# A change to a kernel

A Trainium2 kernel in raw Bass. Each change is traced through the code before it is run; then its result is given, and at the end why.

## The inputs

From the reference program:

~~~python
D_MODEL = 1024
BATCH = 1
SEQ = 512
DEPTH = 1
N_ATTN_HEADS = 8
HEAD_DIM = 64
ATTN_WIDTH = N_ATTN_HEADS * HEAD_DIM
DILATED_PATTERNS = ((128, 1), (512, 4), (2048, 16))
SPAN = 128
MAX_DILATION = 16
PAD_MULT = MAX_DILATION * SPAN
LRU_WIDTH = D_MODEL // 2
N_LRU_BLOCKS = 8
LRU_BLOCK = LRU_WIDTH // N_LRU_BLOCKS
CONV_WIDTH = 4
LRU_C = 8.0
MIX_WIDTH = ATTN_WIDTH + LRU_WIDTH
IN_WIDTH = 3 * ATTN_WIDTH + 2 * LRU_WIDTH
D_FF = 4 * D_MODEL
NORM_EPS = 1e-6
D_MIX = D_MODEL
GLA_WIDTH = D_MIX // 2
S5_WIDTH = D_MIX - GLA_WIDTH
GLA_HEADS = 4
GLA_DV = GLA_WIDTH // GLA_HEADS
GLA_DK = GLA_DV // 2
GLA_LOWRANK = 16
GLA_TAU = 16.0
GLA_CHUNK = 64
S5_CH = 16
S5_GROUPS = S5_WIDTH // S5_CH
S5_STATE = 64
DT_MIN = 1e-3
DT_MAX = 1e-1
N_EXPERTS = 32
TOP_K = 4
D_FF_2 = D_MODEL
SWIGLU_ALPHA = 1.702
SWIGLU_LIMIT = 7.0
MOE_BLOCK = 128
EPS = 1e-6
Q_COLS = GLA_HEADS * GLA_DK
K_COLS = GLA_HEADS * GLA_DK
V_COLS = GLA_WIDTH
G_COLS = GLA_WIDTH
A_COLS = GLA_LOWRANK
def setup_inputs(seed=0):
    out = dict(first_inputs(seed))
    for name, value in second_inputs(seed + 1).items():
        if name != "x":
            out[name + "_2"] = value
    return out
def setup_inputs(seed=0):
    import zlib
    import numpy as np
    out = dict(_drawn_inputs(seed))
    spreads = {}
    factors = {'b_rgate': 8.0,
     'b_igate': 4.831,
     'ffn_post_g_2': 5.256,
     'gla_norm_g_2': 3.123,
     's5_lambda_re_2': 8.0,
     's5_log_dt_2': 3.152,
     's5_b_re_2': 2.979,
     's5_b_im_2': 3.029,
     's5_c_re_2': 3.108,
     's5_c_im_2': 3.003,
     's5_glu_b_2': 8.0,
     'router_b_2': 3.352,
     'exp_b_gu_2': 8.0,
     'exp_b_down_2': 8.0}
    for name, (base, spread) in spreads.items():
        noise = np.random.default_rng([zlib.crc32(name.encode()), seed]).standard_normal(out[name].shape)
        drawn = base * np.exp(spread * noise) if base else spread * noise
        out[name] = __import__('jax').numpy.asarray(drawn.astype(out[name].dtype))
    for name, factor in factors.items():
        out[name] = (out[name] * factor).astype(out[name].dtype)
    return out
~~~

## The kernel

This version passes the check below. Parts that the changes do not touch are left out, as marked.

~~~python
import math
from contextlib import ExitStack
import numpy as np
import concourse.bass as bass
from concourse import mybir
F32 = mybir.dt.float32
F32R = mybir.dt.float32r
I32 = mybir.dt.int32
U32 = mybir.dt.uint32
ALU = mybir.AluOpType
ACT = mybir.ActivationFunctionType
AX = mybir.AxisListType
P = 128
T = 512
NT = T // P
D = 1024
KD = D // P
EPS = 1e-6
HALF = 512
FF = 4 * D
NF = FF // P
HEADS, DH = 8, 64
# ... lines 23 to 29 left out
GH, GDK, GDV, CH = 4, 64, 128, 64
NCH = T // CH
TAU = 16.0
SG, SC, SS = 32, 16, 64
NQ = SG // 2
SL = 8
SNC = T // SL
# ... lines 37 to 43 left out
NE, TOPK = 32, 4
# ... lines 45 to 69 left out
def bank_plan():
    turns, plan, count = [0] * 8, {}, [0]
    def give(key, bank=None):
# ... lines 73 to 80 left out
    def rows(*key):
# ... lines 82 to 85 left out
    keys = [(w, m) for w in ("q", "k", "v", "xr") for m in range(4)]
# ... lines 87 to 102 left out
    rows("wo", 1)
# ... lines 104 to 106 left out
    rows("f2")
    norm(3)
    count[0] = 0
    keys = [("u", m) for m in range(4)] + [("gq", m) for m in range(4)]
    keys += [("pg", s, n) for s in range(2) for n in range(2)]
# ... lines 112 to 121 stand in the diff
    rows("wo", 2)
    norm(4)
    for i in range(NT):
        give(("lg", i), 2 * i)
    give("rk", 1)
    give("first", 3)
    return plan
def weight_plan():
    def columns(name, c, last):
        return [(name, c, 0, None), (name, c, 1, last)]
    def rows(name, order, last):
# ... lines 133 to 143 left out
def program(nc, a, out):
# ... lines 145 to 148 left out
    with ExitStack() as ctx:
        def sb(name, shape, dt=F32):
            return ctx.enter_context(nc.sbuf_tensor(name, shape, dt))
        with ExitStack() as rounded:
# ... lines 153 to 155 left out
            actT = fr("actT", [P, KD, T])
# ... lines 157 to 161 left out
            fr("beside_bias", [P, HALF])
# ... lines 163 to 167 left out
        def scratch(name, shape, dt=F32):
            return nc.dram_tensor(name, shape, dt, kind="Internal").ap()
        sems = {}
        def S(name):
            if name not in sems:
                sems[name] = ctx.enter_context(nc.semaphore(name))
            return sems[name]
        inject_dram = scratch("s5_inject", (P, BLK))
# ... lines 176 to 182 stand in the diff
        plain = sb("plain", [P, 4 * PIECE + 2 * KD * T])
        plain_actT = plain[:, 4 * PIECE:4 * PIECE + KD * T].rearrange("p (k t) -> p k t", k=KD)
        scr = sb("scr", [P, SCR])
        ring = sb("ring", [P, 2 * PIECE])
        x_res = sb("x_res", [P, NT, D])
        ident = sb("ident", [P, P])
        ones = sb("ones", [P, P])
        masks = sb("masks", [P, 2, T])
# ... lines 191 to 193 left out
        step_f = sb("step_f", [P, SNC])
        chunk_go = sb("chunk_go", [P, T])
        before = sb("before", [P, P])
# ... lines 197 to 209 left out
        def view(at, *shape, of=scr):
            ap = of[:, at:at + math.prod(shape)]
            if len(shape) == 1:
                return ap
            names = "abcd"[:len(shape)]
            return ap.rearrange(f"p ({' '.join(names)}) -> p {' '.join(names)}",
                                **dict(zip(names, shape)))
# ... lines 217 to 238 left out
        early = (piece_no["ff_in", 0, 0], piece_no["w_in_2", 3, 0])
# ... lines 240 to 245 left out
        def r32(ap):
            return ap.bitcast(F32R)
# ... lines 248 to 254 left out
        par = view(10240, 3, NQ)
# ... lines 256 to 264 left out
        turn = view(16896, 3, NQ, SNC)
        mod_row = view(20480, HALF)
        silu_rep = view(21504, KD, 32)
        s5_d = sb("s5_d", [SC, SG])
        att_s, att_pt, att_row = view(0, 4, T), view(2048, 2, NT, P), view(3072, T)
        qT, kT, v = view(4096, 4, T), view(6144, 4, T), view(8192, NT, T)
        xr, gr, xc = view(10240, NL, T), view(12288, NL, T), view(14336, NL, T)
        lru_a, lru_u = view(16384, NL, T), view(18432, NL, T)
        hidT = view(4096, NF, T)
        diag = (view(20480, KD, P), view(8192, KD, P))
        def hid_part(k, low):
            if k < 4:
                return spare[:, (4 * low + k) * T:(4 * low + k + 1) * T]
            return actT[:, 4 * low + k % 4, :]
# ... lines 279 to 285 stand in the diff
        g_sT = plain_actT[:, 0:4, :]
# ... lines 287 to 299 stand in the diff
        junk4 = view(20480, D)
        mod_diag = (view(4096, KD, P), view(5120, KD, P))
        gain_row, shift_row = view(15872, D), view(16896, D)
        bias_gu, bias_dn = w_gate[:].rearrange("p a b c -> p (a b c)"), chunk_go[:]
        lg, mask = view(13312, NT, NE), view(13440, NT, NE)
# ... lines 305 to 328 left out
        ps = ctx.enter_context(nc.psum_tensor("ps", [P, 8, HALF], F32))
        bank_full = [S(f"bank_full{b}") for b in range(8)]
        bank_copied = [S(f"bank_copied{b}") for b in range(8)]
        def full(eng, key):
            b, turn_no = plan[key]
            eng.wait_ge(bank_full[b], turn_no + 1)
            return ps[:, b, :]
        def copied(eng, key):
            b, turn_no = plan[key]
            eng.wait_ge(bank_copied[b], turn_no + 1)
        def out_of(key, ins):
            ins.then_inc(bank_copied[plan[key][0]], 1)
# ... lines 341 to 344 left out
            def step(ins):
                n[0] += 1
                ins.then_inc(S(name), 1)
                eng.wait_ge(S(name), n[0])
# ... lines 349 to 363 left out
        def _(sp):
# ... lines 365 to 381 left out
            for dst, src in ((par, a["s5_par"]), (b_r, a["s5_b_re"]), (b_i, a["s5_b_im"]), (c_r, a["s5_c_re"]),
                             (c_i, a["s5_c_im"])):
                sp.dma_start(dst, src).then_inc(S("s5_small_in"), 16)
# ... lines 385 to 392 left out
            for dst, src in small:
                sp.dma_start(dst, src).then_inc(S("small_in"), 16)
# ... lines 395 to 404 left out
            for n in range(2, after_s5):
# ... lines 406 to 413 left out
                if n == piece_no["w_in_2", 0, 0]:
                    full(sp, ("f2", NT - 1, 1))
                    sp.wait_ge(S("inject_stored"), 16 * 2)
                    sp.dma_start(s5_in.rearrange("p q r n -> p (q r n)"), inject_dram).then_inc(S("inject_in"), 16)
            sp.wait_ge(S("ca_stored"), 16 * 4)
            sp.wait_ge(S("taps_stored"), 16 * 2 * SL)
            sp.wait_ge(S("s5_states"), 1)
            sp.dma_start(glu_w, a["s5_glu_w_2"][0].rearrange("(k p) n -> p k n", p=P)).then_inc(S("glu_in"), 16)
            sp.wait_ge(S("split_ready"), after_s5)
            sp.dma_start(s5_w[0], s5_dram[0]).then_inc(S("s5_in"), 16)
# ... lines 424 to 434 stand in the diff
                    sp.dma_start(bias_gu[rows].rearrange("e (b n) -> e b n", b=2),
                                 a["exp_b_gu_2"][0].rearrange("e (b q n) -> e b q n", b=2, q=2)[:, :, par_, :])\
                        .then_inc(S("bias_in"), 16)
                rows = slice(SS * par_, SS * par_ + NE)
                sp.dma_start(bias_dn[rows], a["exp_b_down_2"][0, :, par_ * HALF:(par_ + 1) * HALF])\
# ... lines 440 to 481 left out
        def _(pool):
# ... lines 483 to 500 left out
            nc.gpsimd.memset(chunk_go[:, ::CH], 0.0).then_inc(S("constants"), 1)
            def split_high(n):
                pool.wait_ge(S(f"piece_in{n % 2}"), 16 * (n // 2 + 1))
                used(pool, previous(n))
                three = lambda ap: ap.rearrange("p (a b) -> p a b", b=P)
                if n == BY_POOL[0]:
                    pool.wait_ge(S("split_high"), n)
                nc.gpsimd.tensor_tensor(three(r32(part(n, 0))), three(piece(n % 2)), over(ones[:], 1, PIECE // P), ALU.mult)\
                    .then_inc(S("split_high"), 1)
            def split_low(n):
                pool.wait_ge(S("split_high"), n + 1)
                if n == BY_POOL[0]:
                    pool.wait_ge(S("split_ready"), n)
                nc.gpsimd.tensor_tensor(r32(part(n, 1)), piece(n % 2), part(n, 0), ALU.subtract)\
                    .then_inc(S("split_ready"), 1)
# ... lines 516 to 529 left out
            pool.dma_start(inject_dram[:, 0:6 * HALF], view(18432, 6 * HALF)).then_inc(S("inject_stored"), 16)
            pool.dma_start(inject_dram[:, 6 * HALF:], view(12288, 2 * HALF)).then_inc(S("inject_stored"), 16)
            pool.wait_ge(S("taps_ready"), 1)
            pool.wait_ge(S("toeplitz_zero"), 16 * 2)
            for q8 in range(2):
                tz = s5_dram[q8][:, 0:PIECE].rearrange("p (g n) -> p g n", g=NQ)
                tp = taps[0:SC, q8].rearrange("p r q n -> p (r q) n")
                for j in range(SL):
                    pool.dma_start(tz[j * SC:(j + 1) * SC, :, j * SC:P], tp[:, :, 0:P - j * SC])\
                        .then_inc(S("taps_stored"), 16)
            pool.dma_start(slot_token.rearrange("(b s) o -> b (s o)", s=P),
# ... lines 541 to 547 stand in the diff
            pool.wait_ge(S("slots_cleared"), 32)
            def fill_slots(some):
                for n in some:
                    pool.indirect_dma_start(slot_token[:, :], bass.IndirectOffsetOnAxis(posi[:, n:n + 1], 0),
# ... lines 552 to 554 left out
            def gather(b):
                pool.wait_ge(S("idx_in"), 16 * b - 16)
                pool.wait_ge(S("xgT_full"), b)
                pool.sem_inc(S("gather_clear"), 1)
# ... lines 559 to 565 left out
            def choose_gate(b):
                if not (isinstance(b, int) and b == 0):
                    pool.wait_ge(S("sel_g_used"), b)
                pool.sem_inc(S("choose_clear"), 1)
                hot = onehot[:, :, bass.ds(b, 1)].broadcast_to([P, 2, P])
                nc.gpsimd.tensor_tensor(r32(sel_g[:]), over(ones[:], 1, 2), hot, ALU.mult).then_inc(S("sel_g_ready"), 1)
# ... lines 572 to 594 left out
            pool.sem_inc(S("pick_clear"), 1)
# ... lines 596 to 601 left out
        def _(act):
            step = stepper(act, "act_step")
            af = nc.scalar.activation
            def squares(s, i, dst, *ready):
# ... lines 606 to 609 left out
                af(dst, x_res[:, i, :], ACT.Square, accum_out=r).then_inc(S("norm_sum"), 1)
# ... lines 611 to 617 left out
            def norm_rows(s, i):
                act.wait_ge(S("norm_inv"), NT * (s - 1) + i + 1)
                dst = xn_row(s, i)
                if s == 1 and i >= 2:
                    act.wait_ge(S("norm_low"), i - 1)
                af(dst, x_res[:, i, :], ACT.Copy, scale=st[:, ST_SS + i:ST_SS + i + 1]).then_inc(S("xn_ready"), 1)
            def norm_high(s, i):
                y = xn_row(s, i).rearrange("p (k n) -> p k n", n=P)
                act.wait_ge(S("norm_out"), NT * (s - 1) + i + 1)
                af(r32(actT[:, :, i * P:(i + 1) * P]), y, ACT.Copy).then_inc(S("norm_high"), 1)
            def split_high(n):
                act.wait_ge(S(f"piece_in{n % 2}"), 16 * (n // 2 + 1))
                if n >= 2 and previous(n) is not None:
                    used(act, previous(n))
                if n == BY_POOL[1]:
                    act.wait_ge(S("split_high"), n)
                af(r32(part(n, 0)), piece(n % 2), ACT.Copy).then_inc(S("split_high"), 1)
# ... lines 635 to 653 left out
            af(s5_s[:, 0, :], par[:, 0, :], ACT.Exp).then_inc(S("s5_dt"), 1)
# ... lines 655 to 709 left out
            def rows_high(i):
                bank = full(act, ("at", i)).rearrange("p (m n) -> p m n", m=4)
                af(r32(actT[:, 0:4, i * P:(i + 1) * P]), bank, ACT.Copy).then_inc(S("at_high"), 1)
# ... lines 713 to 766 left out
            def hid_high(k):
# ... lines 768 to 774 left out
                af(r32(hid_part(k, 0)), hidT[:, k, :], ACT.Copy).then_inc(S("hid_high"), 1)
# ... lines 776 to 797 left out
            af(r32(wa_hl[:, 0]), w_a16[:], ACT.Copy).then_inc(S("a16_high"), 1)
# ... lines 799 to 807 left out
            split_high(early[1] + 3)
            act.wait_ge(S("u_stored"), 16 * 4)
            ud = u_dram.rearrange("(g h) (j c) -> j h g c", h=SC, j=SL)
            for j in range(SL):
                act.dma_start(s5_u[j * SC:(j + 1) * SC, :, :], ud[j]).then_inc(S("u_in"), 16)
            split_high(early[1] + 4)
            for m in range(2):
                out_of(("gq", m), af(gq[:, m, :], full(act, ("gq", m)), ACT.Copy, scale=GDK ** -0.5))
            for m in range(2):
# ... lines 817 to 845 stand in the diff
                    for hh in range(2):
                        c = ST_GR + 4 * i + 2 * par_ + hh
                        step(af(a16[:, 0:GDV], bank[:, hh * GDV:(hh + 1) * GDV], ACT.Square,
# ... lines 849 to 865 stand in the diff
            af(r32(router_hl[:, :, 0:NE]), router_w[:], ACT.Copy).then_inc(S("router_high"), 1)
            for n in range(BY_POOL[1], len(pieces)):
                split_high(n)
            last_key = lambda i, n: ("wo", 2, i, n)
# ... lines 870 to 885 left out
            def high_part(b, x):
# ... lines 887 to 890 left out
                af(r32(halves(o % SPLIT)[0]), raw(o % RAW), ACT.Copy).then_inc(S("high"), 1)
# ... lines 892 to 912 left out
            def outputs(b):
                act.wait_ge(S("piece_used"), idx(b + 1, 11) + 1)
                act.wait_ge(S("y_stored"), 16 * b + 16)
                af(y_row, ps[:, 4:6, :].rearrange("p n d -> p (n d)"), ACT.Copy).then_inc(S("y_copied"), 1)
# ... lines 917 to 939 left out
            act.sem_inc(S("y_stored"), 16)
# ... lines 941 to 953 left out
            af(y_row, ps[:, 4:6, :].rearrange("p n d -> p (n d)"), ACT.Copy).then_inc(S("y_copied"), 1)
            store(n_blocks - 1)
            act.wait_ge(S("gate_turned"), 1)
            af(gate_T, ps[:, 6, :], ACT.Copy).then_inc(S("gate_T"), 1)
# ... lines 958 to 964 left out
        def _(dve):
            step = stepper(dve, "dve_step")
            tt, ts, stt = nc.vector.tensor_tensor, nc.vector.tensor_scalar, nc.vector.scalar_tensor_tensor
            cp, scan = nc.vector.tensor_copy, nc.vector.tensor_tensor_scan
# ... lines 969 to 975 left out
            def norm_gain(s, i, gain, shift=None):
# ... lines 977 to 987 left out
                else:
                    dve.sem_inc(S("norm_out"), 1)
            def norm_low(s, i):
# ... lines 991 to 993 left out
                tt(r32(actL[:, :, tile]), y, actT[:, :, tile], ALU.subtract).then_inc(S("norm_low"), 1)
# ... lines 995 to 1002 left out
            def norm_low_last(i):
# ... lines 1004 to 1011 left out
                dve.sem_inc(S("norm_low"), 1)
            def split_low(n):
                dve.wait_ge(S("split_high"), n + 1)
                if n == BY_POOL[1]:
                    dve.wait_ge(S("split_ready"), n)
                tt(r32(part(n, 1)), piece(n % 2), part(n, 0), ALU.subtract).then_inc(S("split_ready"), 1)
# ... lines 1018 to 1193 left out
            def recurrence(m):
# ... lines 1195 to 1202 left out
                tt(r32(actL[:, 4 + m, :]), xc[:, m, :], actT[:, 4 + m, :], ALU.subtract).then_inc(S("rec_ready"), 1)
            mx, nmx = st[:, ST_MX:ST_MX + 8], st[:, ST_MX + 8:ST_MX + 16]
            rden = st[:, ST_RDEN:ST_RDEN + 8]
            def low_parts(name, i, count):
                tile, key = slice(i * P, (i + 1) * P), (name, i)
                dve.wait_ge(S(f"{name}_high"), count)
                bank = ps[:, plan[key][0], :].rearrange("p (m n) -> p m n", m=4)
                out_of(key, tt(r32(actL[:, 0:4, tile]), bank, actT[:, 0:4, tile], ALU.subtract))
# ... lines 1211 to 1233 left out
            def square(m):
# ... lines 1235 to 1239 left out
                stt(lru_u[:, m, :], lru_t, 1.0, lru_u[:, m, :], ALU.add, ALU.mult).then_inc(S("lru_square"), 1)
            dve.wait_ge(S("taps_stored"), 16 * 2 * SL)
# ... lines 1242 to 1262 left out
            def post(s, i, key, gain, done):
# ... lines 1264 to 1267 left out
                for n in range(2):
                    half = slice(n * HALF, (n + 1) * HALF)
# ... lines 1270 to 1273 left out
                tt(x_res[:, i, :], x_res[:, i, :], tmp.rearrange("p n d -> p (n d)"), ALU.add).then_inc(S(done), 1)
                dve.wait_ge(S(done), i + 1)
# ... lines 1276 to 1293 left out
            def hid_low(k):
                dve.wait_ge(S("hid_high"), k + 1)
                tt(r32(hid_part(k, 1)), hidT[:, k, :], hid_part(k, 0), ALU.subtract).then_inc(S("hid_split"), 1)
# ... lines 1297 to 1324 left out
            tt(r32(wa_hl[:, 1]), w_a16[:], wa_hl[:, 0], ALU.subtract).then_inc(S("a16_low"), 1)
            for n in range(3):
                split_low(early[1] + 2 + n)
            for s in range(2):
                for n in range(2):
                    out_of(("pg", s, n), cp(post_g[:, s, n * HALF:(n + 1) * HALF], full(dve, ("pg", s, n))))
            for q8 in range(2):
                for ri in range(2):
                    key = ("D", ri, q8)
                    out_of(key, cp(s5_x[ri][:, q8 * 8:(q8 + 1) * 8, :],
                                   full(dve, key).rearrange("p (q c) -> p q c", q=8)))
            split_low(early[1] + 5)
            for ri in range(2):
                for q8 in range(2):
# ... lines 1339 to 1345 stand in the diff
            step(tt(v0, v0, s5_tmp, ALU.add))
            step(tt(v1, x1, cos, ALU.mult))
            step(tt(s5_tmp, x0, sin, ALU.mult))
# ... lines 1349 to 1360 stand in the diff
                copied(dve, ("za", m))
# ... lines 1362 to 1371 stand in the diff
            step(tt(gq, gq, g_e, ALU.mult))
            step(tt(gk, gk, g_t, ALU.mult))
            dec = st[:, ST_DEC:ST_DEC + 2 * NCH]
# ... lines 1375 to 1386 stand in the diff
            for c in range(NCH - 1):
                for pair in range(2):
                    key = ("gd", pair, c % 2)
                    src = full(dve, key)[:, (c // 2) * GDV:(c // 2 + 1) * GDV]
                    if c == 0:
                        ins = cp(g_st[:, pair, 0, :], src)
                    else:
                        ins = stt(g_st[:, pair, c, :], g_st[:, pair, c - 1, :],
                                  dec[:, NCH * pair + c:NCH * pair + c + 1], src, ALU.mult, ALU.add)
                    if c >= NCH - 3:
                        out_of(key, ins)
# ... lines 1398 to 1400 left out
            for i in range(NT):
                copied(dve, ("og", i))
            og_h = og.rearrange("p i (h d) -> p (i h) d", h=GH)
            step(tt(og_h, og_h, over(gla_g[:], 1, NT * GH), ALU.mult))
            for i in range(NT):
# ... lines 1406 to 1423 stand in the diff
                copied(dve, ("glu", m))
                out_m = sig[:, m % 2, :]
                in_time = out_m.rearrange("p (j c) -> p j c", j=SL)
                step(tt(out_m, yT[:, m, :], out_m, ALU.mult))
# ... lines 1428 to 1433 stand in the diff
            dve.wait_ge(S("bias_high"), 1)
            for par_ in range(2):
                rows = slice(SS * par_ + NE, SS * (par_ + 1))
                ins = tt(r32(bias_hl[rows]), bias_gu[rows].rearrange("p (b n) -> p b n", b=2), bias_hl[rows], ALU.subtract)
            ins.then_inc(S("bias_low"), 1)
            dve.wait_ge(S("router_high"), 1)
            tt(r32(router_hl[:, :, NE:]), router_w[:], router_hl[:, :, 0:NE], ALU.subtract).then_inc(S("router_low"), 1)
            cp(tok_f, tok_id[:])
            cp(slots_f[:, 0:SNC], step_f[:])
            ts(slots_f[:, SNC:], step_f[:], float(SNC), None, ALU.add)
# ... lines 1444 to 1463 left out
            def low_part(b, x):
# ... lines 1465 to 1467 left out
                tt(r32(low), raw(o % RAW), high, ALU.subtract).then_inc(S("low"), 1)
# ... lines 1469 to 1478 left out
            tt(gate[:], top_v[:, :, 0:TOPK], over(top_v[:, :, 0], 2, TOPK), ALU.subtract).then_inc(S("top_diff"), 1)
# ... lines 1480 to 1505 left out
            dve.sem_inc(S("first_lists"), 1)
# ... lines 1507 to 1514 left out
            cp(posi[:], posf).then_inc(S("slots_known"), 1)
# ... lines 1516 to 1525 left out
            cp(blk_e[0:1, 63:64], ov_in[0:1, NE - 1:NE]).then_inc(S("blocks_known"), 1)
# ... lines 1527 to 1548 left out
            def up(b):
# ... lines 1550 to 1556 left out
                stt(h_row, sw_u, 1.0, sw_s, ALU.add, ALU.mult).then_inc(S("sw_done"), 1)
# ... lines 1558 to 1592 left out
            cp(gate_row[:, :, SS:SS + NE], gate_row[:, :, 0:NE]).then_inc(S("gate_rows"), 1)
# ... lines 1594 to 1612 left out
        def _(pe):
            mm = nc.tensor.matmul
            def take(key):
                b, turn_no = plan[key]
                if turn_no:
                    pe.wait_ge(bank_copied[b], turn_no)
                return ps[:, b, :]
            def done(key, ins):
                ins.then_inc(bank_full[plan[key][0]], 1)
# ... lines 1622 to 1639 left out
            def by_column(name, c, keys, tokens=False):
                banks = {}
# ... lines 1642 to 1678 left out
            def by_row(name, order, key, left, s, first_ready, ready, tiles=range(NT)):
                banks = {}
# ... lines 1681 to 1720 left out
            for n in range(8):
                bank = take(("s5b", n))
                for x in range(4):
                    q, ri = divmod(4 * n + x, 2)
# ... lines 1725 to 1727 left out
            for par_ in range(2):
                half = slice(SS * par_, SS * (par_ + 1))
# ... lines 1730 to 1748 left out
            def scores(n):
                i, h = head(n)
                half, keys_n = slice(DH * (h % 2), DH * (h % 2 + 1)), (i + 1) * P
# ... lines 1752 to 1775 left out
            def modulate(x, k):
# ... lines 1777 to 1784 left out
                if k == KD - 1:
                    pe.wait_ge(S("ada_used"), n + 1)
                    pe.sem_inc(bank_full[plan["ada", x][0]], 1)
# ... lines 1788 to 1835 left out
            pe.wait_ge(S("u_in"), 16 * SL)
            for q8 in range(2):
                for ri in range(2):
                    bank = take(("D", ri, q8))
                    for x in range(8):
                        for par_ in range(2):
                            q = 8 * q8 + x
                            half = slice(SS * par_, SS * (par_ + 1))
# ... lines 1844 to 1848 left out
            for k in range(KD):
                ins = three(bank[0:16, :], [r32(wa_hl[:, n, k, :]) for n in range(2)], [r32(x[:, k, :]) for x in (actT, actL)],
                            k == 0, k == KD - 1)
            done("a16", ins)
            copied(pe, "a16")
            for m in range(2):
                done(("za", m), mm(take(("za", m)), w_alpha[:, m * P:(m + 1) * P], a16[0:16, :], start=True, stop=True))
            by_column("w_in_2", 1, [("gv", i) for i in range(NT)], tokens=True)
            by_column("w_in_2", 2, [("og", i) for i in range(NT)], tokens=True)
            pe.wait_ge(S("gla_keys"), 1)
            for i in range(NT):
                bank = take(("ke", i))
# ... lines 1861 to 1937 stand in the diff
                    bank = take(("pm", s, n))
                    for k in range(4):
                        ins = mm(bank[:, k * P:(k + 1) * P], ones[:], mod_diag[s][:, 4 * n + k, :], start=True, stop=True)
                    done(("pm", s, n), ins)
            by_row("w_out_2", (0, 1), lambda i, n: ("wo", 2, i, n), act_k, 3, lambda i: copied(pe, ("gt", i)),
                   lambda i: pe.wait_ge(S("s5_out"), 4))
            transposes(4, NT - 2)
            for i in range(NT):
# ... lines 1946 to 1948 left out
                bank = take(("lg", i))
# ... lines 1950 to 2035 left out
            for i in range(NT):
                if bias_bank[i] == 4:
                    pe.wait_ge(S("y_copied"), n_blocks)
                for n in range(2):
                    rows = slice(SS * n, SS * n + NE)
# ... lines 2041 to 2052 left out
    step = np.broadcast_to(np.asarray(inputs["s5_log_dt_2"]).reshape(SG, 1), (SG, SS))
# ... lines 2054 to 2064 left out
        two = np.zeros((P, NL, P), w.dtype)
# ... lines 2066 to 2080 left out
~~~

## The check

Each version is built for the chip and then run in the instruction-level simulator with its race detector on. The run must end, and the outputs must be finite and agree with the reference within bounds. A version can fail by a data race, a semaphore race, a deadlock, NaN or inf, wrong values, a read of memory that it has not written, or a refusal by the build. The simulator fills memory that was never written with NaN and refuses most reads of bytes that still belong to an earlier tile.

## Change 1, to the kernel above

~~~diff
--- before.py
+++ after.py
@@ -112,10 +112,10 @@
     keys += [("D", ri, q8) for q8 in range(2) for ri in range(2)] + ["a16"]
     keys += [("za", m) for m in range(2)] + [("gv", i) for i in range(NT)] + [("og", i) for i in range(NT)]
     keys += [("ke", i) for i in range(NT)] + [("gs", h) for h in range(GH)]
-    keys += [("Y", par, q8) for q8 in range(2) for par in range(2)]
     keys += [("gd", pair, cp) for pair in range(2) for cp in range(2)]
-    keys += [("go", i, par) for i in range(NT) for par in range(2)] + [("gt", i) for i in range(NT)]
-    keys += [("glu", m) for m in range(4)]
+    keys += [("Y", 0), ("Y", 1), ("Y", 2), ("yt", 0), ("Y", 3), ("yt", 1), ("yt", 2)]
+    keys += [("go", 0, 0), ("go", 0, 1), ("yt", 3)] + [("go", i, par) for i in range(1, NT) for par in range(2)]
+    keys += [(name, n) for n in range(4) for name in ("glu", "gt")]
     keys += [("pm", s, n) for s in range(2) for n in range(2)]
     for key in keys:
         give(key)
@@ -176,7 +176,6 @@
         s5_dram = [scratch(f"s5_response{q8}", (P, BLK)) for q8 in range(2)]
         turn_dram = scratch("s5_turn", (P, 3 * NQ * SNC))
         u_dram = scratch("u_dram", (T, T))
-        y_dram = scratch("y_dram", (T, T))
         xs_dram = scratch("xs_dram", (T, D))
         slot_token = scratch("slot_token", (SLOTS, 1), I32)
         y_slots = scratch("y_slots", (SLOTS, D))
@@ -279,7 +278,7 @@
         def xn_row(s, i):
             return xn[:, i % 2, :] if s == 1 else xn_4[:, i, :]
         gq, gk, g_t, g_b, g_e = (view(4096 + 1024 * n, 2, T) for n in range(5))
-        g_end, g_endr, g_row = g_b, view(8192, NT, GH * GDK), view(6144, 2, T)
+        g_end, g_endr, g_row = g_b, view(8192, NT, GH * GDK), view(6144, NT, T)
         gv, og = view(9216, NT, T), view(11264, NT, T)
         g_st = view(13312, 2, NCH - 1, GDV)
         a16 = view(15360, T)
@@ -287,13 +286,14 @@
         uT = view(17920, 4, T)
         s5_u = view(15872, SG, SNC)
         s5_x = [view(17920 + 1024 * ri, NQ, SNC) for ri in range(2)]
-        s5_v = [view(13312 + 1024 * ri, NQ, SNC) for ri in range(2)]
+        s5_w0 = [view(13312 + 1024 * ri, NQ, SNC) for ri in range(2)]
+        s5_v = [view(2048 + 1024 * ri, NQ, SNC) for ri in range(2)]
         s5_in = view(9216, NQ, 2, P)
         s5_w = [ring[:], plain[:, 0:BLK]]
         glu_w = view(0, NG, HALF)
         s5_turn = view(0, 3, NQ, SNC)
         s5_tmp = view(19968, NQ, SNC)
-        s5_y = view(17920, SG, SNC)
+        s5_y = view(17920, 4, HALF)
         yT = view(15872, 4, T)
         sig = view(19968, 2, T)
         xs = view(8192, NT, D)
@@ -424,11 +424,9 @@
             sp.wait_ge(S("split_used"), used_count(after_s5 - 2))
             sp.dma_start(s5_w[1], s5_dram[1]).then_inc(S("s5_in_2"), 16)
             assert after_s5 % 2 == 0
-            full(sp, ("Y", 1, 0))
+            full(sp, ("Y", 1))
             load_piece(after_s5)
             load_piece(after_s5 + 1)
-            sp.wait_ge(S("y5_stored"), 16 * SL)
-            sp.dma_start(yT, y_dram.rearrange("(m p) n -> p m n", p=P)).then_inc(S("y5_in"), 16)
             for par_ in range(2):
                 for z in range(2):
                     rows = slice(SS * par_ + NE * z, SS * par_ + NE * (z + 1))
@@ -541,7 +539,7 @@
                            zero[0:MAX_BLOCKS + 1, 0:P].bitcast(I32)).then_inc(S("slots_cleared"), 16)
             pool.dma_start(y_slots[NE * P:, :].rearrange("(s b) (h d) -> s (b h) d", s=P, h=4),
                            over(zero[:], 1, 4 * (SLOTS // P - NE))).then_inc(S("slots_cleared"), 16)
-            full(pool, ("Y", 1, 1))
+            full(pool, ("Y", 3))
             for n in range(*BY_POOL):
                 split_high(n)
                 split_low(n)
@@ -817,29 +815,29 @@
                 out_of(("gq", 2 + m), af(gk[:, m, :], full(act, ("gq", 2 + m)), ACT.Copy))
             split_high(early[1] + 5)
             out_of("a16", af(a16[0:16, :], full(act, "a16")[0:16, :], ACT.Copy))
+            split_high(early[1] + 6)
             act.wait_ge(S("gla_abs"), 1)
             step(af(g_b, g_b, ACT.Exp, scale=-1.0))
             af(g_b, g_b, ACT.Ln, bias=1.0).then_inc(S("gla_log"), 1)
+            split_high(early[1] + 7)
             act.wait_ge(S("gla_cum"), 1)
             step(af(g_e, g_b, ACT.Exp, scale=-1.0 / TAU))
             af(g_t, g_b, ACT.Exp, scale=1.0 / TAU).then_inc(S("gla_exp"), 1)
-            split_high(early[1] + 6)
             for i in range(NT):
                 out_of(("gv", i), af(gv[:, i, :], full(act, ("gv", i)), ACT.Copy))
-            split_high(early[1] + 7)
             for i in range(NT):
                 out_of(("og", i), af(og[:, i, :], full(act, ("og", i)), ACT.Silu))
-            for q8 in range(2):
-                for par_ in range(2):
-                    bank = full(act, ("Y", par_, q8))
-                    dst = s5_y.rearrange("p (q r) c -> p q r c", r=2)[:, q8 * 8:(q8 + 1) * 8, par_, :]
-                    out_of(("Y", par_, q8), af(dst, bank.rearrange("p (q c) -> p q c", q=8), ACT.Copy))
-            for par_ in range(2):
-                for q8 in range(2):
-                    copied(act, ("Y", par_, q8))
-            yd = y_dram.rearrange("(g h) (j c) -> j h g c", h=SC, j=SL)
-            for j in range(SL):
-                act.dma_start(yd[j], s5_y[j * SC:(j + 1) * SC, :, :]).then_inc(S("y5_stored"), 16)
+            for m in range(4):
+                bank = full(act, ("Y", m))
+                out_of(("Y", m), af(s5_y[:, m, :].rearrange("p (j x h) -> p x j h", j=SL, h=SC),
+                                   bank.rearrange("p (x j h) -> p x j h", j=SL, h=SC), ACT.Copy))
+            for m in range(4):
+                bank = full(act, ("yt", m))
+                ins = af(yT[:, m, :], bank, ACT.Gelu_apprx_tanh)
+                out_of(("yt", m), ins)
+            for m in range(4):
+                copied(act, ("yt", m))
+            act.sem_inc(S("y5_gelu"), 1)
             for i in range(NT):
                 for par_ in range(2):
                     bank = full(act, ("go", i, par_))
@@ -849,17 +847,13 @@
                                 accum_out=st[:, c:c + 1]))
                 r = st[:, ST_GR + 4 * i:ST_GR + 4 * i + 4]
                 af(r, r, ACT.Sqrt, scale=1.0 / GDV, bias=eps[:, 0:1]).then_inc(S("gla_root"), 1)
-            for i in range(NT):
-                bank = full(act, ("gt", i)).rearrange("p (m n) -> p m n", m=4)
-                af(r32(actT[:, 0:4, i * P:(i + 1) * P]), bank, ACT.Copy).then_inc(S("gt_high"), 1)
-            act.wait_ge(S("y5_in"), 16)
-            for m in range(4):
-                af(yT[:, m, :], yT[:, m, :], ACT.Gelu_apprx_tanh).then_inc(S("y5_gelu"), 1)
             for m in range(4):
                 bank = full(act, ("glu", m))
                 if m >= 2:
                     act.wait_ge(S("s5_out"), m - 1)
                 out_of(("glu", m), af(sig[:, m % 2, :], bank, ACT.Sigmoid, bias=col("s5_glu_b_2", m)))
+                bank = full(act, ("gt", m)).rearrange("p (m n) -> p m n", m=4)
+                af(r32(actT[:, 0:4, m * P:(m + 1) * P]), bank, ACT.Copy).then_inc(S("gt_high"), 1)
             act.wait_ge(S("bias_in"), 16 * 6)
             af(r32(bias_hl[:]), bias_gu.rearrange("p (b n) -> p b n", b=2), ACT.Copy).then_inc(S("bias_high"), 1)
             act.wait_ge(S("s5_out"), 4)
@@ -1339,7 +1333,7 @@
                     copied(dve, ("D", ri, q8))
             dve.wait_ge(S("turn_in"), 16)
             cos, sin, decay = (s5_turn[:, n] for n in range(3))
-            x0, x1, v0, v1 = s5_x[0], s5_x[1], s5_v[0], s5_v[1]
+            x0, x1, v0, v1 = s5_x[0], s5_x[1], s5_w0[0], s5_w0[1]
             flat = lambda x: x.rearrange("p q c -> p (q c)")
             step(tt(v0, x0, cos, ALU.mult))
             step(tt(s5_tmp, x1, sin, ALU.mult))
@@ -1349,12 +1343,15 @@
             step(tt(v1, v1, s5_tmp, ALU.subtract))
             step(scan(flat(x0), flat(decay), flat(v0), 0.0, ALU.mult, ALU.add))
             step(scan(flat(x1), flat(decay), flat(v1), 0.0, ALU.mult, ALU.add))
+            ends, starts = (lambda x: x[:, :, 0:SNC - 1]), (lambda x: x[:, :, 1:SNC])
+            for ri in range(2):
+                step(nc.vector.memset(s5_v[ri][:, :, 0:1], 0.0))
             step(tt(v0, x0, cos, ALU.mult))
             step(tt(s5_tmp, x1, sin, ALU.mult))
-            step(tt(v0, v0, s5_tmp, ALU.subtract))
+            step(tt(starts(s5_v[0]), ends(v0), ends(s5_tmp), ALU.subtract))
             step(tt(v1, x0, sin, ALU.mult))
             step(tt(s5_tmp, x1, cos, ALU.mult))
-            tt(v1, v1, s5_tmp, ALU.add).then_inc(S("s5_states"), 1)
+            tt(starts(s5_v[1]), ends(v1), ends(s5_tmp), ALU.add).then_inc(S("s5_states"), 1)
             for m in range(2):
                 out_of(("za", m), ts(g_t[:, m, :], full(dve, ("za", m)), col("b_alpha_2", m), None, ALU.add))
             for m in range(2):
@@ -1362,10 +1359,12 @@
             stt(g_b, g_t, -1.0, g_t, ALU.mult, ALU.max).then_inc(S("gla_abs"), 1)
             dve.wait_ge(S("gla_abs"), 1)
             step(ts(g_t, g_t, -1.0, 0.0, ALU.mult, ALU.max))
+            split_low(early[1] + 6)
             dve.wait_ge(S("gla_log"), 1)
             step(tt(g_t, g_t, g_b, ALU.add))
             step(scan(g_b[:, 0, :], chunk_go[:], g_t[:, 0, :], 0.0, ALU.mult, ALU.add))
             scan(g_b[:, 1, :], chunk_go[:], g_t[:, 1, :], 0.0, ALU.mult, ALU.add).then_inc(S("gla_cum"), 1)
+            split_low(early[1] + 7)
             dve.wait_ge(S("gla_exp"), 1)
             for m in range(4):
                 copied(dve, ("gq", m))
@@ -1375,12 +1374,10 @@
             step(cp(dec.rearrange("p (m c) -> p m c", m=2), g_e[:, :, CH - 1::CH]))
             ends = lambda x: x.rearrange("p m (c t) -> p (m c) t", t=CH)
             tt(ends(g_end), ends(gk), over(dec, 2, CH), ALU.mult).then_inc(S("gla_keys"), 1)
-            split_low(early[1] + 6)
-            split_low(early[1] + 7)
+            for i in range(NT):
+                out_of(("ke", i), cp(g_endr[:, i, :], full(dve, ("ke", i))[:, 0:GH * GDK]))
             full(dve, ("og", NT - 1))
             step(nc.vector.memset(g_sT, 0.0))
-            for i in range(NT):
-                out_of(("ke", i), cp(g_endr[:, i, :], full(dve, ("ke", i))[:, 0:GH * GDK]))
             for h in range(GH):
                 out_of(("gs", h), nc.vector.copy_predicated(g_sT[:, h, :], gla_mask.rearrange("p i n -> p (i n)"),
                                                             full(dve, ("gs", h))))
@@ -1406,18 +1403,14 @@
                 r = st[:, ST_GR + 4 * i:ST_GR + 4 * i + 4]
                 dve.wait_ge(S("gla_root"), i + 1)
                 step(nc.vector.reciprocal(r, r))
-                if i >= 2:
-                    full(dve, ("gt", i - 2))
                 for par_ in range(2):
                     bank = ps[:, plan[("go", i, par_)][0], :]
                     for hh in range(2):
                         h = 2 * hh + par_
-                        ins = stt(g_row[:, i % 2, h * GDV:(h + 1) * GDV], bank[:, hh * GDV:(hh + 1) * GDV],
+                        ins = stt(g_row[:, i, h * GDV:(h + 1) * GDV], bank[:, hh * GDV:(hh + 1) * GDV],
                                   r[:, 2 * par_ + hh:2 * par_ + hh + 1], og[:, i, h * GDV:(h + 1) * GDV],
                                   ALU.mult, ALU.mult)
                     out_of(("go", i, par_), ins)
-            for i in range(NT):
-                low_parts("gt", i, i + 1)
             for n, vec in enumerate((st[:, ST_MOD + KD:ST_MOD + 2 * KD], mod[:, 3 * KD:4 * KD])):
                 tt(mod_diag[n], over(ident[:], 1, KD), over(vec, 2, P), ALU.mult).then_inc(S("mod_diag"), 1)
             for m in range(4):
@@ -1428,6 +1421,7 @@
                 high, low = (x[:, 4 + m, :].rearrange("p (c j) -> p j c", j=SL) for x in (actT, actL))
                 step(cp(r32(high), in_time))
                 tt(r32(low), in_time, high, ALU.subtract).then_inc(S("s5_out"), 1)
+                low_parts("gt", m, m + 1)
             for n, row in enumerate((gain_row, shift_row)):
                 for h in range(2):
                     out_of(("pm", n, h), cp(row[:, h * HALF:(h + 1) * HALF], full(dve, ("pm", n, h))))
@@ -1861,77 +1855,103 @@
                 for m in range(2):
                     ins = nc.tensor.transpose(bank[:, m * P:(m + 1) * P], g_end[:, m, i * P:(i + 1) * P], ident[:])
                 done(("ke", i), ins)
-            for h in range(GH):
-                half = slice(GDK * (h % 2), GDK * (h % 2 + 1))
-                bank = take(("gs", h))
+            for pair in range(2):
+                banks = [take(("gs", 2 * pair + hh)) for hh in range(2)]
                 for i in range(NT):
                     tile = slice(i * P, (i + 1) * P)
-                    ins = mm(bank[:, tile], gk[half, h // 2, tile], gq[half, h // 2, tile], start=True, stop=True)
-                done(("gs", h), ins)
+                    for hh in range(2):
+                        half = slice(GDK * hh, GDK * (hh + 1))
+                        ins = mm(banks[hh][:, tile], gk[half, pair, tile], gq[half, pair, tile], start=True, stop=True)
+                        if i == NT - 1:
+                            done(("gs", 2 * pair + hh), ins)
             for i in range(NT):
                 copied(pe, ("ke", i))
                 copied(pe, ("gv", i))
-            pe.wait_ge(S("s5_states"), 1)
-            for q8 in range(2):
-                pe.wait_ge(S("s5_in_2" if q8 else "s5_in"), 16)
+            for pair in range(2):
+                banks = [take(("gd", pair, cp_)) for cp_ in range(2)]
+                for z in range(NCH // 2):
+                    for cp_, hh in ((0, 0), (1, 1), (0, 1), (1, 0)):
+                        h, rows = 2 * pair + hh, slice(CH * cp_, CH * (cp_ + 1))
+                        if 2 * z + cp_ < NCH - 1:
+                            ins = mm(banks[cp_][GDK * hh:GDK * (hh + 1), z * GDV:(z + 1) * GDV],
+                                     g_endr[rows, z, h * GDK:(h + 1) * GDK], gv[rows, z, h * GDV:(h + 1) * GDV],
+                                     start=True, stop=True)
+                            if (z, cp_, hh) in ((NCH // 2 - 1, 0, 1), (NCH // 2 - 2, 1, 0)):
+                                done(("gd", pair, cp_), ins)
+            def responses(m):
+                q8 = m // 2
                 wt = s5_w[q8][:, 0:PIECE].rearrange("p (r q n) -> p r q n", r=2, n=P)
                 wr = s5_w[q8][:, PIECE:].rearrange("p (q r n) -> p q r n", r=2, n=P)
-                for par_ in range(2):
-                    half = slice(SS * par_, SS * (par_ + 1))
-                    bank = take(("Y", par_, q8))
-                    for x in range(8):
-                        q = 8 * q8 + x
-                        mm(bank[:, x * SNC:(x + 1) * SNC], wt[:, par_, x, :], s5_u[:, 2 * q + par_, :],
-                           start=True, stop=False)
-                        for ri in range(2):
-                            ins = mm(bank[:, x * SNC + 1:(x + 1) * SNC], wr[half, x, ri, :],
-                                     s5_v[ri][half, q, 0:SNC - 1], start=False, stop=(ri == 1))
-                    done(("Y", par_, q8), ins)
-            for pair in range(2):
-                for cp_ in range(2):
-                    bank = take(("gd", pair, cp_))
-                    rows = slice(CH * cp_, CH * (cp_ + 1))
-                    for c in range(cp_, NCH - 1, 2):
-                        for hh in range(2):
-                            h = 2 * pair + hh
-                            ins = mm(bank[GDK * hh:GDK * (hh + 1), (c // 2) * GDV:(c // 2 + 1) * GDV],
-                                     g_endr[rows, c // 2, h * GDK:(h + 1) * GDK], gv[rows, c // 2, h * GDV:(h + 1) * GDV],
-                                     start=True, stop=True)
-                    done(("gd", pair, cp_), ins)
+                bank = take(("Y", m))
+                places = [(h, x) for k in range(4) for h, x in ((0, k), (1, k ^ 1))]
+                o = lambda h, x: bank[SNC * h:SNC * (h + 1), x * P:(x + 1) * P]
+                for h, x in places:
+                    g = 8 * m + 4 * h + x
+                    mm(o(h, x), s5_u[:, g, :], wt[:, g % 2, g // 2 % 8, :], start=True, stop=True)
+                for ri in range(2):
+                    for h, x in places:
+                        g = 8 * m + 4 * h + x
+                        half = slice(SS * (g % 2), SS * (g % 2 + 1))
+                        ins = mm(o(h, x), s5_v[ri][half, g // 2, :], wr[half, g // 2 % 8, ri, :],
+                                 start=False, stop=True, skip_group_check=True)
+                done(("Y", m), ins)
+            def turn_responses(m):
+                copied(pe, ("Y", m))
+                bank = take(("yt", m))
+                for j in range(SL):
+                    for h in range(2):
+                        half = slice(SNC * h, SNC * (h + 1))
+                        ins = mm(bank[half, j * SNC:(j + 1) * SNC], s5_y[half, m, j * SNC:(j + 1) * SNC], ident[half, half],
+                                 start=True, stop=True)
+                done(("yt", m), ins)
+            def gla_out(i):
+                banks = [take(("go", i, par_)) for par_ in range(2)]
+                o = lambda par_, hh: banks[par_][:, hh * GDV:(hh + 1) * GDV]
+                for hh in range(2):
+                    for par_ in range(2):
+                        h = 2 * hh + par_
+                        mm(o(par_, hh), g_sT[:, h, i * P:(i + 1) * P], gv[:, i, h * GDV:(h + 1) * GDV], start=True, stop=True)
+                for hh in range(2):
+                    for par_, x in ((0, 0), (1, 1), (0, 1), (1, 0)):
+                        c, half = 2 * i + x, slice(GDK * par_, GDK * (par_ + 1))
+                        if c:
+                            ins = mm(o(par_, hh)[CH * x:CH * (x + 1), :], gq[half, hh, c * CH:(c + 1) * CH],
+                                     g_st[half, hh, c - 1, :], start=False, stop=True, skip_group_check=True)
+                            if hh == 1 and (par_, x) in ((0, 1), (1, 0 if i else 1)):
+                                done(("go", i, par_), ins)
+            pe.wait_ge(S("s5_states"), 1)
+            pe.wait_ge(S("s5_in"), 16)
+            responses(0)
+            responses(1)
+            pe.wait_ge(S("s5_in_2"), 16)
+            responses(2)
+            turn_responses(0)
+            responses(3)
+            turn_responses(1)
+            turn_responses(2)
             for h in range(GH):
                 copied(pe, ("gs", h))
             for pair in range(2):
                 for cp_ in range(2):
                     copied(pe, ("gd", pair, cp_))
-            for i in range(NT):
-                for par_ in range(2):
-                    bank = take(("go", i, par_))
-                    half = slice(GDK * par_, GDK * (par_ + 1))
-                    for hh in range(2):
-                        h = 2 * hh + par_
-                        o = bank[:, hh * GDV:(hh + 1) * GDV]
-                        mm(o, g_sT[:, h, i * P:(i + 1) * P], gv[:, i, h * GDV:(h + 1) * GDV], start=True, stop=True)
-                        for x in range(2):
-                            c = 2 * i + x
-                            if c:
-                                ins = mm(o[CH * x:CH * (x + 1), :], gq[half, hh, c * CH:(c + 1) * CH],
-                                         g_st[half, hh, c - 1, :], start=False, stop=True, skip_group_check=True)
-                    done(("go", i, par_), ins)
-            for i in range(NT):
-                copied(pe, ("go", i, 0))
-                copied(pe, ("go", i, 1))
-                bank = take(("gt", i))
-                for m in range(4):
-                    ins = nc.tensor.transpose(bank[:, m * P:(m + 1) * P], g_row[:, i % 2, m * P:(m + 1) * P], ident[:])
-                done(("gt", i), ins)
+            gla_out(0)
+            turn_responses(3)
+            for i in range(1, NT):
+                gla_out(i)
             pe.wait_ge(S("glu_in"), 16)
             w = glu_w
-            pe.wait_ge(S("y5_gelu"), 4)
+            pe.wait_ge(S("y5_gelu"), 1)
             for m in range(4):
                 bank = take(("glu", m))
                 for k in range(4):
                     ins = mm(bank, w[:, k, m * P:(m + 1) * P], yT[:, k, :], start=(k == 0), stop=(k == 3))
                 done(("glu", m), ins)
+                copied(pe, ("go", m, 0))
+                copied(pe, ("go", m, 1))
+                bank = take(("gt", m))
+                for k in range(4):
+                    ins = nc.tensor.transpose(bank[:, k * P:(k + 1) * P], g_row[:, m, k * P:(k + 1) * P], ident[:])
+                done(("gt", m), ins)
             for s in range(2):
                 pe.wait_ge(S("mod_diag"), s + 1)
                 for n in range(2):
~~~

### Trace

1. Hunks in order.
- bank_plan: Y keys become ("Y", m), "yt" keys are added, and gd moves ahead of Y.
- y_dram is dropped.
- g_row grows to 6144..8192.
- The old s5_v becomes s5_w0 at 13312, s5_v moves to 2048..4096, and s5_y is reshaped at 17920.
- SP waits on ("Y", 1) and drops the y5 load; Pool waits on ("Y", 3).
- ACT moves splits +6 and +7 earlier, copies Y into s5_y, does Gelu from "yt" into yT, and interleaves glu with gt.
- DVE writes shifted states into s5_v, moves split_low and the ke copies, indexes g_row by i, and moves low_parts.
- PE reorders gs, gd, responses, turn_responses, gla_out, glu and gt.

2. Bank turns, counting modulo 8 from u at bank 0. gs takes 7,0,1,2 and gd 3,4,5,6. Y0 is 7, Y1 0, Y2 1, yt0 2, Y3 3, yt1 4, yt2 5, go00 6, go01 7, yt3 0. go10..go31 take 1..6. glu0 is 7, gt0 0, glu1 1, gt1 2, glu2 3, gt2 4, glu3 5, gt3 6; pm takes 7,0,1,2. Does PE issue in the order each bank is given? Within every bank it does: bank 0 goes gs1, Y1, yt3, gt0, and PE issues them so.

3. Can PE block for ever? Y3 needs gd00 copied, which DVE does after gs; both are already issued on PE. go11 needs yt0 copied; ACT does that after Y3 is full, and responses(3) precedes gla_out(1). go31 (bank 6) needs go00 copied by DVE, which needs gla_root 1. ACT reaches that after yt3, and `turn_responses(3)` comes right after gla_out(0). glu2 on ACT waits for s5_out 1, which DVE posts after glu0, before low_parts("gt", 0). No cycle appears.

4. The moved splits: ACT issues split_high(+6) before waiting on gla_abs, and DVE issues split_low(+6) after gla_abs is incremented. If previous(+6) is the gv weights, PE's gv work needs splits +4 and +5 and the a16 copy, all earlier on both engines. The lines of previous() are left out; on the printed order nothing waits backwards.

5. Does s5_v at 2048..4096 destroy anything live? s5_turn is 3*16*64 = 3072 words from 0, so decay occupies 2048..3072, under s5_v[0]. Both scans that read decay are `step`ped before the memset of s5_v; afterwards only cos and sin (0..2048) are read. glu_w loads into 0.. after s5_states, and 4*512 words end at 2048. Column 0 comes from the memset, columns 1..63 from `starts(...)`, so all 64 are written. The unprinted views could share these words; that stays open.

6. g_st (13312..15104) now lies over s5_w0. Its writer is DVE, many step waits after v1 was read. g_row's new half is g_b/g_end; PE's ke transposes read it, and DVE passed full(("ke", i)) before it writes g_row. g_endr over g_e: the last reads of g_e (gq product, dec) are stepped first.

7. yT (15872..17920) is s5_u. ACT writes yT[0] only after its first loop passed full(("Y", 3)), so responses(3) has read s5_u. s5_y over s5_x: PE waits s5_states first, and x0, x1 were read by stepped instructions. `copied(act, ("yt", m))` for all four precedes the y5_gelu increment, so the count of 1 suffices.

8. Layout of the turn. Y is [64 c, 128 (j,h)] per group; the ACT copy puts (j,x,h) in the row; the j-block transposed by ident lands at partition 64h + 16x + ch, column 64j + c. That is the (j c) order that `in_time` expects. It fits.

9. Done counts. gd: the last bank 0 write is (z=3, cp 0, hh 1), the last bank 1 write is (z=2, cp 1, hh 0), since c=7 is skipped; both match. go, i=0: x=0 is skipped, so par 1 ends at (1,1), matched by `1, 0 if i else 1`. For i≥1 it ends at (1,0).

10. Accumulation in responses(m). The start loop runs eight `start=True` matmuls into one bank in the order (h,x) = (0,0),(1,1),(0,1),(1,0),(0,2),(1,3),(0,3),(1,2). Only then come the `start=False` ones. Does a later start disturb an earlier group? The Trainium skill's PSUM page states that a first_mm matmul clears the written bits of the whole 2 KiB bank over the quadrants it writes, keeping the data, and that a non-first matmul overwrites where the bit is clear.

11. By hand for h=0, quadrants 0 and 1. After (0,0), columns 0..127 are set. (0,1) clears the bank and sets 128..255. (0,2) leaves only 256..383. (0,3) leaves only 384..511. At ri=0, (0,0) with start=False finds its bits clear, overwrites the Toeplitz product and sets the bits; ri=1 then adds. So x=0,1,2 hold only the state response, and x=3 holds all three terms. For h=1 the last start is (1,2), so x=0,1,3 lose their first product. Six of eight groups per bank are wrong. The removed code finished each x's three matmuls before the next start, so no open sum was cleared.

12. gla_out(i) has the same shape. The starts run hh=0 then hh=1 into each banks[par_], columns 0..127 then 128..255. The second start clears the bits of the first. For hh=0 the `g_st` matmul, start=False, then overwrites the intra-chunk product on partitions CH*x..; hh=1 is right. In tile 0 only x=1 is hit; from tile 1 both halves are. `skip_group_check=True` sits on exactly these accumulating calls, so a group check would not necessarily stop them.

13. PE row tiles. In responses, (0,0) reads rows 0..63 and (0,1) rows 64..127 into the same bank and quadrants. The PSUM page warns that different row tiles writing one bank × quadrant at once collide. Between them stands (1,1), on rows 64..127, and it streams 128 columns, as many as (0,0). Overlap looks short but is not excluded by a wait; it is a possible conflict, not a certain one.

14. Weighing. The cleared written bits act on every schedule: most S5 groups lose their direct term and two of four GLA heads lose the intra-chunk term. All values stay finite, since overwritten data is legitimate product data. They feed wo 2, the residual and the router, so the output should move well past tolerance. The row-tile conflict ranks below it. The forecast is wrong values.

Verdict before the run: it gives wrong values (chance of passing: 17 in 100).

### Result

The version failed with a data race.

~~~text
PsumBankConflict: PSUM bank conflict (core 0): PE WRITE(ps) and the earlier PE WRITE(ps) both use PSUM bank 7, partitions 0-31, and nothing orders them: the earlier instruction is PE instruction #3563 and engine PE is only synchronized with PE instructions through #3517. PSUM collision: two Tensor Engine matmuls from different row tiles (stationary operands at SBUF partitions 0 and 64, tiling mode 64x64) write the same PSUM bank quadrant (partitions 0-63 and 0-63) without ordering. The PE array runs different row tiles of one tiling mode concurrently; on trn2 this is NRT error 1004 (PSUM_COLLISION) at 4 or more fp32 columns per matmul and silently wrong sums at 1-2 columns.
Prior Instruction I-8051 :  PE Matmult out=[dt.float32@ps_set+3584:[[4096, 64], [1, 128]]] in=[dt.float32@ring_set+2048:[[4096, 64], [1, 128]], dt.float32@scr_set+2048:[[21760, 64], [1, 64]]] start_tensor_calc=False stop_tensor_calc=True tile_size=(64, 64) tile_position=(0, 0) 
Current Instruction I-8053 :  PE Matmult out=[dt.float32@ps_set+3712:[[4096, 64], [1, 128]]] in=[dt.float32@ring_set+264192:[[4096, 64], [1, 128]], dt.float32@scr_set+1394688:[[21760, 64], [1, 64]]] start_tensor_calc=False stop_tensor_calc=True tile_size=(64, 64) tile_position=(64, 0) 
~~~

## Trying a fix

Step 13 found it: I-8051 (3584) is h=0, x=0, tile row 0; I-8053 (3712) is x=1, row 64, both in bank 7. A semaphore wait must separate the parities. Steps 10 to 12 name lost sums, so each accumulation now finishes before the next start in `responses` and `gla_out`.

~~~diff
--- before.py
+++ after.py
@@ -1879,4 +1879,5 @@
                             if (z, cp_, hh) in ((NCH // 2 - 1, 0, 1), (NCH // 2 - 2, 1, 0)):
                                 done(("gd", pair, cp_), ins)
+            parity_step = stepper(pe, "response_parity")
             def responses(m):
                 q8 = m // 2
@@ -1884,15 +1885,18 @@
                 wr = s5_w[q8][:, PIECE:].rearrange("p (q r n) -> p q r n", r=2, n=P)
                 bank = take(("Y", m))
-                places = [(h, x) for k in range(4) for h, x in ((0, k), (1, k ^ 1))]
                 o = lambda h, x: bank[SNC * h:SNC * (h + 1), x * P:(x + 1) * P]
-                for h, x in places:
-                    g = 8 * m + 4 * h + x
-                    mm(o(h, x), s5_u[:, g, :], wt[:, g % 2, g // 2 % 8, :], start=True, stop=True)
-                for ri in range(2):
+                for k in (0, 2, 1, 3):
+                    places = ((0, k), (1, k ^ 1))
                     for h, x in places:
                         g = 8 * m + 4 * h + x
-                        half = slice(SS * (g % 2), SS * (g % 2 + 1))
-                        ins = mm(o(h, x), s5_v[ri][half, g // 2, :], wr[half, g // 2 % 8, ri, :],
-                                 start=False, stop=True, skip_group_check=True)
+                        mm(o(h, x), s5_u[:, g, :], wt[:, g % 2, g // 2 % 8, :], start=True, stop=True)
+                    for ri in range(2):
+                        for h, x in places:
+                            g = 8 * m + 4 * h + x
+                            half = slice(SS * (g % 2), SS * (g % 2 + 1))
+                            ins = mm(o(h, x), s5_v[ri][half, g // 2, :], wr[half, g // 2 % 8, ri, :],
+                                     start=False, stop=True, skip_group_check=True)
+                    if k == 2:
+                        parity_step(ins)
                 done(("Y", m), ins)
             def turn_responses(m):
@@ -1912,5 +1916,4 @@
                         h = 2 * hh + par_
                         mm(o(par_, hh), g_sT[:, h, i * P:(i + 1) * P], gv[:, i, h * GDV:(h + 1) * GDV], start=True, stop=True)
-                for hh in range(2):
                     for par_, x in ((0, 0), (1, 1), (0, 1), (1, 0)):
                         c, half = 2 * i + x, slice(GDK * par_, GDK * (par_ + 1))
~~~

For k = 0 and 2, h=0 uses only row tile 0 and h=1 only row tile 64. After the wait the tiles swap, so no bank quadrant sees two unordered ones. Each start now follows finished sums on its quadrants, so the cleared bits cost nothing. One more semaphore is needed; the moved splits and the reused scratch words, which rest partly on left-out lines, could still hide a race. A pass is more likely than not. Chance of passing: 69 in 100.

The patched version passed the check.

The run confirms that the patch, whose new order of k and one wait per bank after k = 2 separate the row tiles, ends the reported conflict; the wait was not tried alone, and the patch was not run on a chip. The patch cures the fault and gives up the overlap across that wait and the run of starts before the state matmuls. "must separate the parities" is too strong: a bank per parity would do as well. The `gla_out` hunk and the regrouped starts were not tested alone, so the run does not show that they were needed; the case for them is that of steps 10 to 12.

## Why change 1 failed

The deciding rule stands in the message and on the Trainium skill's PSUM page: different row tiles of one tiling mode may not write one bank and quadrant at the same time, and software must order them. The removed code gave each parity its own bank, `take(("Y", par_, q8))`, which protected it.

A chip is exposed too: the page reports error 1004 at 4 or more columns, and these write 128. Whether this issue order overlaps in time there was not measured.

The trace in hindsight. Step 13 found the very pair, then went wrong: "Overlap looks short but is not excluded by a wait; it is a possible conflict, not a certain one." It let the (1, 1) matmul between them and equal streaming lengths soften a hazard that the checker judges by ordering, not duration. No wait stands in the loop, and the check's text says the race detector is on, so the report is certain and comes before any comparison of outputs. Step 14 repeated the error by ranking it below the wrong values.

Steps 10 to 12 hold by the skill page's rule: later `start=True` matmuls clear the bits of earlier columns. The failing run stopped before showing that effect, so its values are not known. The patched version does not have that fault: in `responses` and `gla_out` each sum is finished before the next start on its bank and quadrants. The bank count in step 2 agrees with the message.

To carry over. When matmuls whose operands span fewer than 128 rows are reordered or regrouped into shared PSUM banks, list the row tile of every write per bank and quadrant; writes to one bank and quadrant from two different row tiles of one tiling mode, with nothing but queue order between them, are a race to this checker, however short the overlap seems.
